# A change to a kernel

A Trainium2 kernel in raw Bass. Each change is traced through the code before it is run; then its result is given, and at the end why.

## The inputs

From the reference program:

~~~python
D_MODEL = 2048
BATCH = 1
SEQ = 256
DEPTH = 1
CTX_LEN = 256
GRID_W = 64
MLA_HEADS = 8
QK_NOPE_DIM = 128
QK_ROPE_DIM = 64
V_HEAD_DIM = 128
Q_LORA_RANK = 512
KV_LORA_RANK = 256
MLA_WIDTH = MLA_HEADS * V_HEAD_DIM
ATTN_SCALE = (QK_NOPE_DIM + QK_ROPE_DIM) ** -0.5
ROPE_BASE = 10000.0
Q_BLOCK = 128
CONV_WIDTH = D_MODEL - MLA_WIDTH
CONV_K = 3
Q_END = Q_LORA_RANK
KV_END = Q_END + KV_LORA_RANK
KR_END = KV_END + QK_ROPE_DIM
IN_COLS = KR_END + 3 * CONV_WIDTH
N_EXPERTS = 32
N_EXPERT_GROUPS = 4
TOPK_GROUPS = 2
TOP_K = 4
EXPERT_FF = 256
SHARED_FF = 512
ROUTED_SCALE = 2.5
N_MOD = 6
NORM_EPS = 1e-6
kernel_name = "hybrid_mla_shortconv_moe_dit_block"
_drawn_inputs = setup_inputs
def setup_inputs(seed: int = 0) -> dict:
    key = jax.random.key(seed)
    ks = jax.random.split(key, 26)
    f32 = jnp.float32
    def nrm(k, shape, s):
        return jax.random.normal(k, shape, f32) * s
    def gain(k, shape):
        return 1.0 + 0.02 * jax.random.normal(k, shape, f32)
    d = D_MODEL
    return {
        "x": nrm(ks[0], (BATCH, SEQ, d), 1.0),
        "c": nrm(ks[1], (BATCH, d), 1.0),
        "ctx": nrm(ks[2], (BATCH, CTX_LEN, d), 1.0),
        "c_ctx": nrm(ks[3], (d,), 1.0),
        "w_mod": nrm(ks[4], (DEPTH, d, N_MOD * d), 0.5 * d ** -0.5),
        "b_mod": nrm(ks[5], (DEPTH, N_MOD * d), 0.02),
        "attn_norm": gain(ks[6], (DEPTH, d)),
        "w_in": nrm(ks[7], (DEPTH, d, IN_COLS), d ** -0.5),
        "q_a_norm": gain(ks[8], (DEPTH, Q_LORA_RANK)),
        "w_q_b": nrm(ks[9], (DEPTH, Q_LORA_RANK, MLA_HEADS * (QK_NOPE_DIM + QK_ROPE_DIM)), Q_LORA_RANK ** -0.5),
        "kv_a_norm": gain(ks[10], (DEPTH, KV_LORA_RANK)),
        "w_kv_b": nrm(ks[11], (DEPTH, KV_LORA_RANK, MLA_HEADS * (QK_NOPE_DIM + V_HEAD_DIM)), KV_LORA_RANK ** -0.5),
        "conv_w": nrm(ks[12], (DEPTH, CONV_K, CONV_WIDTH), CONV_K ** -0.5),
        "o_norm_mla": gain(ks[13], (DEPTH, MLA_WIDTH)),
        "o_norm_conv": gain(ks[14], (DEPTH, CONV_WIDTH)),
        "w_out": nrm(ks[15], (DEPTH, d, d), d ** -0.5),
        "ffn_norm": gain(ks[16], (DEPTH, d)),
        "w_router": nrm(ks[17], (DEPTH, d, N_EXPERTS), d ** -0.5),
        "router_bias": nrm(ks[18], (DEPTH, N_EXPERTS), 0.01),
        "w_exp_gate": nrm(ks[19], (DEPTH, N_EXPERTS, d, EXPERT_FF), d ** -0.5),
        "w_exp_up": nrm(ks[20], (DEPTH, N_EXPERTS, d, EXPERT_FF), d ** -0.5),
        "w_exp_down": nrm(ks[21], (DEPTH, N_EXPERTS, EXPERT_FF, d), EXPERT_FF ** -0.5),
        "w_sh_gate": nrm(ks[22], (DEPTH, d, SHARED_FF), d ** -0.5),
        "w_sh_up": nrm(ks[23], (DEPTH, d, SHARED_FF), d ** -0.5),
        "w_sh_down": nrm(ks[24], (DEPTH, SHARED_FF, d), SHARED_FF ** -0.5),
        "final_norm": gain(ks[25], (d,)),
    }
def setup_inputs(seed=0):
    import zlib
    import numpy as np
    out = dict(_drawn_inputs(seed))
    spreads = {}
    factors = {'attn_norm': 3.251,
     'q_a_norm': 7.341,
     'o_norm_mla': 3.425,
     'o_norm_conv': 3.056,
     'final_norm': 2.717}
    for name, (base, spread) in spreads.items():
        noise = np.random.default_rng([zlib.crc32(name.encode()), seed]).standard_normal(out[name].shape)
        drawn = base * np.exp(spread * noise) if base else spread * noise
        out[name] = __import__('jax').numpy.asarray(drawn.astype(out[name].dtype))
    for name, factor in factors.items():
        out[name] = (out[name] * factor).astype(out[name].dtype)
    return out
~~~

## The kernel

This version passes the check below. Parts that the changes do not touch are left out, as marked.

~~~python
from contextlib import ExitStack
import numpy as np
import concourse.bass as bass
from concourse import mybir
from concourse.alu_op_type import AluOpType as ALU
ACT = mybir.ActivationFunctionType
AX = mybir.AxisListType
F32 = mybir.dt.float32
BF16 = mybir.dt.bfloat16
I32 = mybir.dt.int32
P = 128
D = 2048
T = 256
KC = D // P
HEADS, NOPE, ROPE, VD = 8, 128, 64, 128
QL, KVL = 512, 256
CW = D - HEADS * VD
KR0 = QL + KVL
CONV0 = KR0 + ROPE
NE, NG, FF = 32, 4, 256
EPS = 1e-6
# ... lines 22 to 27 left out
C_ID, C_ONE, C_ROTQ, C_DUP, C_ROTK = 0, 128, 256, 384, 512
# ... lines 29 to 41 left out
PLACE = [2 * s + h for s in (0, 1, 2, 3, 0, 1, 2, 3, 0, 1, 4, 2, 3, 0, 1, 4, 2, 3, 0, 5) for h in range(2)]
# ... lines 43 to 55 left out
V_AN, V_QN, V_KN, V_CW, V_OM, V_OC, V_FN = 0, 16, 20, 22, 46, 54, 62
NVEC = 78
# ... lines 58 to 65 left out
        for half in range(2):
# ... lines 67 to 89 left out
def block_kernel(nc, x, c, ctx_in, c_ctx, w_mod, b_mod, attn_norm, w_in, q_a_norm, w_q_b, kv_a_norm, w_kv_b,
                 conv_w, o_norm_mla, o_norm_conv, w_out, ffn_norm, w_router, router_bias,
                 w_exp_gate, w_exp_up, w_exp_down, w_sh_gate, w_sh_up, w_sh_down, final_norm, consts, out):
    with ExitStack() as stack:
        def sb(name, shape, dt=F32):
            return stack.enter_context(nc.sbuf_tensor(name, shape, dt))
        def sem(name):
            return stack.enter_context(nc.semaphore(name))
# ... lines 98 to 104 left out
        part = sb("part", [P, 2, 512])
        modT = sb("modT", [P, 96, 2])
        csT = sb("csT", [P, KC, 32])
# ... lines 108 to 112 left out
        vrow, brow = vbrow[:, 0:P], vbrow[:, P:2 * P]
        crow = sb("crow", [P, P])
        csil = sb("csil", [32, P])
        vecT = sb("vecT", [P, NVEC])
        bT = sb("bT", [P, 96])
        bT2 = sb("bT2", [P, 2 * KC])
        fnT = sb("fnT", [P, KC])
        amul = sb("amul", [P, KC, 2])
        amul2 = sb("amul2", [P, KC])
        stat = sb("stat", [P, 16])
# ... lines 123 to 131 left out
        tiny = sb("tiny", [P, 160])
# ... lines 133 to 136 left out
        xs = slot[4].rearrange("p (t d) -> p t d", t=2)
# ... lines 138 to 146 left out
        def unit(n):
            at = PLACE[n]
# ... lines 149 to 155 left out
        WI = KR0 + ROPE
        WI_SEM = (2, 1, 0, 5)
        wiq = [slot[s][:, 0:4 * WI].rearrange("p (k n) -> p k n", k=4) for s in WI_SEM]
        early = [buf.rearrange("p (k n) -> p k n", k=4) for buf in
# ... lines 160 to 179 left out
        nT = nreg[:, :].rearrange("p (c t) -> p c t", c=KC)
# ... lines 181 to 201 left out
        yparts.append([yes[:, 3072:3584], yes[:, 3584:4096],
                       csT[:, :, :].rearrange("p c n -> p (c n)").bitcast(BF16)[:, 0:512]])
# ... lines 204 to 207 left out
        homes += [conv[:, 1280:1536], cst[:, C_ROTQ:C_ROTQ + 256], csT[:, 0:8, :].rearrange("p c n -> p (c n)"), yspare[:, :], vbrow[:, :],
                  rtmp[:, 0:256]]
        yfirst = [[homes[3 * n + a].bitcast(BF16) for a in range(3)] for n in range(4)]
        yrest = [part[:, 0, :], part[:, 1, :]]
        slot_weight = tiny[:, 123:124]
# ... lines 213 to 216 left out
        ident, ones = cst[:, C_ID:C_ID + P], cst[:, C_ONE:C_ONE + P]
        cosT, sinT = cst[:, C_COS:C_COS + T], cst[:, C_SIN:C_SIN + T]
        sum4 = cst[:, C_SUM4:C_SUM4 + 32]
        before, iota = cst[:, C_TRI:C_TRI + P], cst[:, C_COS:C_COS + IOTA]
        low = cst[:, C_LOW:C_LOW + NG * NG].rearrange("p (a b) -> p a b", a=NG)
        tie, block_of, expert_of = cst[:, C_TIE:C_TIE + NE], cst[:, C_BLK:C_BLK + 4], cst[:, C_EXP:C_EXP + 1]
        ps = stack.enter_context(nc.psum_tensor("ps", [P, 8, 512], F32))
        LAT_BANKS, CTX_BANKS = (0, 2, 4), (1, 3, 5)
# ... lines 225 to 229 left out
        hsum = tiny[:, 140:148].rearrange("p (t n) -> p t n", t=2)
        finsum = tiny[:, 148:156].rearrange("p (t n) -> p t n", t=2)
        negmax, rowsum, rowmax, inverse = (tiny[:, 32:36], tiny[:, 36:40], tiny[:, 40:44], tiny[:, 44:48])
        small_in, x_in, ctx_ld, router_in, gain_in = (sem("small_in"), sem("x_in"), sem("ctx_ld"), sem("router_in"),
                                                      sem("gain_in"))
        w_full = [sem(f"w_full{s}") for s in range(6)]
# ... lines 236 to 242 stand in the diff
        shift_ready, shift_full, shift_out, nT_shift = (sem("shift_ready"), sem("shift_full"), sem("shift_out"),
                                                        sem("nT_shift"))
        xT_lat, xT_ctx = sem("xT_lat"), sem("xT_ctx")
        squares, xs_ready, amul_ready, xT_full, nT_lat, nT_ctx = (sem("squares"), sem("xs_ready"), sem("amul_ready"),
                                                                  sem("xT_full"), sem("nT_lat"), sem("nT_ctx"))
# ... lines 248 to 284 left out
        mean_sq, root, mean_wide, root_wide = sem("mean_sq"), sem("root"), sem("mean_wide"), sem("root_wide")
# ... lines 286 to 288 left out
        wm = w_mod[0].rearrange("(c p) n -> p c n", p=P)
        wi = w_in[0].rearrange("(c p) n -> p c n", p=P)
# ... lines 291 to 297 left out
        su = w_sh_up[0].rearrange("(q p j) n -> p q j n", q=4, j=4)
        sd = w_sh_down[0].rearrange("(c p) n -> p c n", p=P)
        def k_of(s, k):
            return slot[s].rearrange("p (k n) -> p k n", k=k)
        def by_row(v, n):
# ... lines 303 to 312 stand in the diff
        ATT_GROUP, OUT_GROUP = 16, 20
        ACC_STEPS = (5, 5, 5, 5, 4, 4, 4, 0)
        SUM_IN = {4: 17, 7: 18}
        OUT_SUM_AT = {1: 19, 2: 20, 3: 21, }
# ... lines 317 to 319 left out
        def _(sp):
            sp.dma_start(xres[:, :, :], x[0].rearrange("(t p) d -> p t d", p=P)).then_inc(x_in, 16)
            sp.dma_start(cst[:, :], consts[:, 0:NCONST]).then_inc(cst_in, 16)
            sp.dma_start(crow[0:KC, :], c.rearrange("b (c p) -> (b c) p", p=P)).then_inc(small_in, 16)
            sp.dma_start(crow[KC:2 * KC, :], c_ctx.rearrange("(c p) -> c p", p=P)).then_inc(small_in, 16)
            for at, src in ((V_AN, attn_norm[0]), (V_QN, q_a_norm[0]), (V_KN, kv_a_norm[0]), (V_OM, o_norm_mla[0]),
                            (V_OC, o_norm_conv[0]), (V_FN, ffn_norm[0])):
                n = src.shape[0] // P
                sp.dma_start(vrow[at:at + n, :], src.rearrange("(c p) -> c p", p=P)).then_inc(small_in, 16)
# ... lines 329 to 344 stand in the diff
            def wait_used(j):
                n, q = 2 + j // 4, j % 4
                if q == 3:
                    sp.wait_ge(mod_rows, n + 1)
                else:
                    sp.wait_ge(m_used, 3 * (n - 2) + q + 1)
            def load_early(n):
                for q in range(4):
# ... lines 353 to 355 left out
                    elif j >= 5:
                        sp.wait_ge(mod_rows, 2)
                    elif j == 1:
                        sp.wait_ge(xT_full, KC)
                    sp.dma_start(early[j % 7], mod_block(MOD_ORDER[n], 4 * q, 4)).then_inc(unit_in[j % 7], 16)
            def load_group(n, g, slots_, freed=None):
                for q in range(4):
                    if freed:
                        freed(n, q)
                    sp.dma_start(slots_[q], wm[:, 4 * q:4 * q + 4, bass.ds(g * 512, 512)]).then_inc(m_full[q], 16)
            def freed_by_pe(n, q):
                wait_used((22, 23, 17, 18)[q])
# ... lines 368 to 379 stand in the diff
                sp.dma_start(k_of(s, KC), wi[:, :, bass.ds(col + i * 256, 256)]).then_inc(w_full[s], 16)
            sp.wait_ge(mod_rows, 7)
            load_conv(0, 0, CONV0 + CW)
            load_group(8, 12, mslot, freed_by_pe)
# ... lines 384 to 396 left out
            for at, src in ((bT2[:, 0:KC], b_mod[0, 3 * D:4 * D]), (bT2[:, KC:2 * KC], b_mod[0, 4 * D:5 * D]),
                            (fnT[:, :], ffn_norm[0])):
                sp.dma_start(at.rearrange("p (q j) -> p q j", q=4), src.rearrange("(q p j) -> p q j", q=4, j=4))\
                  .then_inc(cols_in, 16)
            for s in range(2):
                sp.wait_ge(conv_full, 20 + 2 * s)
                sp.dma_start(slot[s][:, 0:3072].rearrange("p (k n) -> p k n", k=4), wq[:, :, 768 * s:768 * s + 768])\
                  .then_inc(w_full[s], 16)
            sp.wait_ge(conv_full, 24)
            sp.dma_start(k_of(2, 2), wkv).then_inc(w_full[2], 16)
            sp.dma_start(wr[:, :, :].rearrange("p (q j) n -> p q (j n)", q=4),
                         w_router[0].rearrange("(q p j) n -> p q (j n)", q=4, j=4)).then_inc(router_in, 16)
            sp.dma_start(rb[:, :], router_bias.to_broadcast([P, NE])).then_inc(router_in, 16)
            def load_out(j):
                (n, half), (s, use) = W_OUT[j], WO_USE[j]
                if j >= 3:
                    sp.wait_ge(wo_full if j % 2 == 0 else wo_half, (j - 3) // 2 + 1)
                sp.dma_start(k_of(s, 8), wo[:, 8 * half:8 * half + 8, 512 * n:512 * n + 512]).then_inc(w_full[s], 16)
            sp.wait_ge(conv_full, 24)
            sp.dma_start(gaB, b_mod[:, 2 * D:3 * D].to_broadcast([P, D])).then_inc(bias_in, 16)
# ... lines 417 to 420 left out
            sp.dma_start(gfB, b_mod[:, 5 * D:6 * D].to_broadcast([P, D])).then_inc(bias_in, 16)
# ... lines 422 to 439 left out
            def load_shared_up(i, src, half):
                s = SH_UP[i][0]
                for q in range(4):
                    sp.dma_start(slot[s][:, 1024 * q:1024 * q + 1024].rearrange("p (j n) -> p j n", j=4),
                                 src[:, q, :, 256 * half:256 * half + 256]).then_inc(w_full[s], 16)
# ... lines 445 to 515 left out
            sp.dma_start(gainB, final_norm.rearrange("(a d) -> a d", a=1).to_broadcast([P, D])).then_inc(gain_in, 16)
            for half in range(2):
                for t, done in ((0, fin_dve), (1, fin_act)):
                    sp.wait_ge(done, 2 * half + 2)
# ... lines 520 to 524 left out
        def _(pool):
            nc.gpsimd.memset(csT[:, :, :], 0.0).then_inc(zeroed, 1)
            nc.gpsimd.memset(upad[:, :, :], 0.0).then_inc(zeroed, 1)
            nc.gpsimd.memset(yspare[:, :], 0.0).then_inc(zeroed, 1)
            nc.gpsimd.memset(tiny[:, 16:30], 0.0).then_inc(zeroed, 1)
            roots = [0]
            def power(v):
                roots[0] += 1
                pool.wait_ge(mean_sq, roots[0])
                nc.gpsimd.tensor_tensor(v, v, cst[:, C_HALF:C_HALF + 1].to_broadcast(list(v.shape)), ALU.pow)\
                    .then_inc(root, 1)
            pool.wait_ge(cst_in, 16)
            power(tiny[:, 8:10])
            power(tiny[:, 10:12])
# ... lines 539 to 556 left out
            power(stat[:, 10:12])
# ... lines 558 to 560 left out
                nc.gpsimd.tensor_tensor(gained[:, 512 * n:512 * n + 512], xres[:, 1, 512 * n:512 * n + 512],
                                        gainB[:, 512 * n:512 * n + 512], ALU.mult).then_inc(fin_gain, 1)
            power(stat[:, 14:16])
        @block.tensor
        def _(pe):
# ... lines 566 to 579 stand in the diff
            def mod_sum(n):
                pe.wait_ge(acc_done, 16 * (n - 8) + 16)
                pe.wait_ge(modT_done, n)
            def mod_sum_cols(n, b):
                mod_sum(n)
                for j in range(4):
                    ins = mm(ps[:, 5, j:j + 1], sorted_part[:, b, 128 * j:128 * j + 128], ones[:, 0:1], True, True)
                ins.then_inc(mod_cols, 1)
            def mod_sum_wide(n):
                mod_sum(n)
                mm(ps[:, 5, :], ones, part[:, n % 2, :], True, True).then_inc(mod_cols, 1)
            def last_sums():
                for n in (22, 23):
                    pe.wait_ge(acc_done, 16 * (n - 8) + 16)
                    mm(ps[:, n - 16, :], ones, part[:, n % 2, :], True, True).then_inc(mod_cols, 1)
            def group_rows(n, bank):
                for k in range(KC):
                    q = k // 4
                    j = 4 * (n - 2) + q
                    if k % 4 == 0:
                        pe.wait_ge(unit_in[j % 7], 16 * (j // 7 + 1 + (j % 7 >= 5)))
                    ins = mm(ps[32 * (k % 4):32 * (k % 4) + 32, bank, :], csT[:, k, :], early[j % 7][:, k % 4, :],
# ... lines 602 to 620 stand in the diff
                        pe.wait_ge(done, j - 2)
                    for k in (2 * j, 2 * j + 1):
                        for t in range(2):
                            at = T * (k % 2) + 128 * t
                            ins = nc.tensor.transpose(ps[:, banks[j % 3], at:at + 128], rows[:, t, 128 * k:128 * k + 128],
# ... lines 626 to 675 stand in the diff
                kv_set(s, 0)
                mod_cols_of(2 * s, 0, 7)
                step_group(2 * s + 1)
                rotary_set(s)
                mod_cols_of(2 * s + 1, 1, 7)
                kv_set(s, 1)
            def shift_products():
                pe.wait_ge(shift_ready, LATE)
                pe.wait_ge(q_sq, 4)
                for bank, at, end in ((2, 0, QL), (3, QL, WI)):
                    for k in range(4 * LATE):
                        ins = mm(ps[32 * (k % 4):32 * (k % 4) + 32, bank, 0:end - at], shift_cols[:, k, :],
                                 wiq[k // 4][:, k % 4, at:end], k < 4, k >= 4 * LATE - 4)
                    ins.then_inc(shift_full, 1)
            def bias_columns():
# ... lines 691 to 693 left out
                mm(ps[0:64, 7, 396:398], shift_rows[:, KR0:WI], sum4[:, 0:2], True, True).then_inc(shift_full, 1)
# ... lines 695 to 703 left out
            def first_conv(ks):
                w = k_of(0, KC)
                for n, k in enumerate(ks):
                    if k < 4 * LATE:
                        pe.wait_ge(nT_shift, k + 1)
                    ins = mm(ps[:, BANKS_C[0], 0:T], w[:, k, 0:128], nT[:, k, 0:T], k == 4 * LATE, k == 4 * LATE - 1)
                if ks[-1] == 4 * LATE - 1:
                    ins.then_inc(conv_full, 1)
            def conv_blocks(i, s, banks, ms=(0, 1)):
                pe.wait_ge(w_full[s], 16 * i + 16 * 3)
                w = k_of(s, KC)
                for m in ms:
                    for k in range(KC):
                        ins = mm(ps[:, banks[m], 0:T], w[:, k, 128 * m:128 * m + 128], nT[:, k, 0:T],
                                 k == 0, k == KC - 1)
                    ins.then_inc(conv_full, 1)
            pe.wait_ge(w_full[0], 16 * 3)
# ... lines 721 to 735 left out
            with pe.Fori(1, 4) as i:
                conv_blocks(i, 0, BANKS_C, (0,))
                pe.wait_ge(modT_done, 2 * i + 8)
# ... lines 739 to 761 left out
            for s in range(2):
                w = slot[s][:, 0:3072].rearrange("p (k h n) -> p k h n", k=4, h=4)
                pe.wait_ge(w_full[s], 16 * USES)
# ... lines 765 to 775 left out
            pe.wait_ge(w_full[2], 16 * USES)
            pe.wait_ge(modT_done, 16)
# ... lines 778 to 835 left out
            for (n, half), (s, use) in zip(W_OUT, WO_USE):
                pe.wait_ge(w_full[s], 16 * use)
# ... lines 838 to 858 left out
                ins.then_inc(wo_full if half == 0 else wo_half, 1)
# ... lines 860 to 866 left out
            pe.wait_ge(modT_done, 22)
# ... lines 868 to 905 left out
            def shared_up(i, m, ks=range(KC)):
                s, use = SH_UP[2 * i + m // 2]
                if ks[0] == 0:
                    if m % 2 == 0:
                        pe.wait_ge(w_full[s], 16 * (use + 3))
# ... lines 911 to 924 left out
            nc.tensor.transpose(ps[:, 6, 0:128], vrow[:, :], ident).then_inc(sort_full, 1)
# ... lines 926 to 1099 left out
        def _(sc):
            def copy(o, i_):
                return nc.scalar.activation(o, i_, ACT.Copy)
            sc.wait_ge(x_in, 16)
            for t in range(2):
                nc.scalar.activation(nreg[:, 2048 * t:2048 * t + 2048], xres[:, t, :], ACT.Square,
                                     accum_out=stat[:, t:t + 1]).then_inc(squares, 1)
# ... lines 1107 to 1113 stand in the diff
                nc.scalar.activation(squared[:, 2048 * t:2048 * t + 2048], ctxs[:, t, :], ACT.Square,
                                     accum_out=stat[:, t + 2:t + 3]).then_inc(squares, 1)
            def rows_out(n, bank, b, first):
                sc.wait_ge(mod_rows, n + 1)
                if not first:
                    sc.wait_ge(mod_cols, n - 1)
# ... lines 1120 to 1136 stand in the diff
                        ins = nc.scalar.activation(nT[:, k, T:2 * T], nT[:, k, T:2 * T], ACT.Identity, bias=modT[:, k, 1:2],
                                                   scale=amul[:, k, 1:2])
                    ins.then_inc(nT_ctx, 1)
            for m in range(4):
                sc.wait_ge(q_full, m + 1)
                copy(q_raw[:, m, :], ps[:, m, 0:T]).then_inc(q_sq, 1)
            for n in (6, 7):
                rows_out(n, 7, n % 2, False)
            for n in range(2):
                sc.wait_ge(shift_full, n + 1)
                at, end, bank = ((0, QL, 2), (QL, WI, 3))[n]
                copy(shift_rows[:, at:end], ps[:, bank, 0:end - at]).then_inc(shift_out, 1)
# ... lines 1149 to 1173 left out
            with sc.Fori(0, 4) as i:
                sc.wait_ge(modT_done, 2 * i + 8)
                for m in range(2):
                    sc.wait_ge(conv_full, 6 * i + m + 1)
                    copy(gcs[:, m, :], ps[:, BANKS_C[m], 0:T]).then_inc(gc_out, 1)
            for j in range(0, 28, 2):
# ... lines 1180 to 1195 left out
                copy(dst, src).then_inc(proj_act, 1)
# ... lines 1197 to 1250 left out
            sc.wait_ge(root, 3)
            sc.wait_ge(mods_ready, 1)
            for n in range(3):
                nc.scalar.activation(by_row(xh[:, 1, 512 * n:512 * n + 512], 128), by_col(xres[:, 1, 512 * n:512 * n + 512]),
                                     ACT.Identity, scale=stat[:, 11:12]).then_inc(xh_act, 1)
# ... lines 1256 to 1264 left out
            copy(part[:, 0, 0:T], ps[:, 4, 0:T]).then_inc(rt_copied, 1)
# ... lines 1266 to 1268 left out
            for t in range(2):
                copy(parts[0][:, t, :], xh[:, t, :]).then_inc(split_act, 1)
            def shared_silu(n):
                sc.wait_ge(sh_gate, n + 1)
                nc.scalar.activation(shS[n], ps[:, n if n < 2 else 2 + n, 0:T], ACT.Silu).then_inc(sh_silu, 1)
            shared_silu(0)
            for t in range(2):
                sc.wait_ge(split_ready, t + 1)
                copy(parts[1][:, t, :], xh[:, t, :]).then_inc(split_act, 1)
# ... lines 1278 to 1285 left out
            def pair_pass(t, ahead=True, first=False, over=False):
# ... lines 1287 to 1291 left out
                nc.scalar.activation(act[:, 0, :], ps[:, 2, 0:FF], ACT.Silu).then_inc(silu_done, 1)
# ... lines 1293 to 1295 left out
                copy(actT[:, :, :].rearrange("p k s -> p (k s)"), ps[:, 3, 256:512]).then_inc(actT_out, 1)
                if ahead:
                    tokens_out(t + 1, 0)
                for n in range(4 if ahead or over else 0):
                    sc.wait_ge(y_gate, 4 * t + (n + 1))
                    copy(yparts_of(t)[n][0], ygate[:, n % 2, :]).then_inc(y_high, 1)
                    sc.wait_ge(y_rest, 4 * t + (n - 3 if over else n + 1))
                    copy(yparts_of(t)[n][1], yrest[n % 2]).then_inc(y_mid, 1)
# ... lines 1304 to 1353 left out
            sc.wait_ge(root, 4)
            for n in range(4):
                sc.wait_ge(fin_gain, n + 1)
                nc.scalar.activation(xres[:, 1, 512 * n:512 * n + 512], gained[:, 512 * n:512 * n + 512], ACT.Identity,
                                     scale=stat[:, 15:16]).then_inc(fin_act, 1)
        @block.vector
        def _(ve):
            V = nc.vector
            steps = [0]
            def link(ins):
                steps[0] += 1
                ins.then_inc(v_step, 1)
                ve.wait_ge(v_step, steps[0])
            roots = [0]
            wide = [0]
            def mean_square_wide(o, i_, n):
                V.tensor_scalar(o, i_, 1.0 / n, EPS, ALU.mult, ALU.add).then_inc(mean_wide, 1)
# ... lines 1371 to 1377 left out
            def rsqrt(o, i_, n):
                V.tensor_scalar(o, i_, 1.0 / n, EPS, ALU.mult, ALU.add).then_inc(mean_sq, 1)
                roots[0] += 1
                ve.wait_ge(root, roots[0])
            ve.wait_ge(squares, 2)
# ... lines 1383 to 1394 stand in the diff
                                ps[:, bank, :].rearrange("p (c q r) -> p c r q", c=4, q=4)[:, :, 0:2, :], AX.X, ALU.add)\
                    .then_inc(modT_done, 1)
            def accumulate(n, b, slots_=mslot, quarters=range(4), ks=range(4), by_feature=False):
                acc = part[:, b, :]
                for q in quarters:
                    if q == ks[0] == 0:
                        ve.wait_ge(mod_cols, n - 1)
                    if ks[0] == 0:
                        ve.wait_ge(m_full[q], 16 * (n - 7))
                    for k in ks:
                        w, scale = slots_[q][:, k, :], csT[:, 4 * q + k, 0:1]
# ... lines 1406 to 1416 left out
            def sum_out(n, g):
                ve.wait_ge(mod_cols, n + 1)
                V.tensor_copy(modT[:, bass.ds(4 * g, 4), 0:1], ps[:, 5, 0:4].unsqueeze(2)).then_inc(modT_done, 1)
            def gate_out(n, bank=5):
                gate, m = (gaB, n - ATT_GROUP) if n < OUT_GROUP else (gfB, n - OUT_GROUP)
                chunk = gate[:, 512 * m:512 * m + 512]
# ... lines 1423 to 1436 stand in the diff
                at = 4 * MOD_ORDER[n]
                link(V.tensor_tensor(modT[:, at:at + 4, :], modT[:, at:at + 4, :],
                                     bT[:, at:at + 4].unsqueeze(2).to_broadcast([P, 4, 2]), ALU.add))
                return V.scalar_tensor_tensor(out=amul[:, at - 16:at - 12, :], in0=modT[:, at:at + 4, :], scalar=1.0,
                                              in1=vecT[:, V_AN + at - 16:V_AN + at - 12].unsqueeze(2).to_broadcast([P, 4, 2]),
                                              op0=ALU.add, op1=ALU.mult)
            def shift_of(n, out_):
                cols_out(n, MOD_ORDER[n], 7)
# ... lines 1445 to 1458 stand in the diff
                    else:
                        ins = V.tensor_scalar(nT[:, k, 0:T], nT[:, k, 0:T], amul[:, k, 0:1], modT[:, k, 0:1], ALU.mult, ALU.add)
                    ins.then_inc(nT_lat, 1)
            for s in range(LATE):
                shift_of(6 + s, shift_cols[:, 4 * s:4 * s + 4, 0:2]).then_inc(shift_ready, 1)
                ve.wait_ge(shift_ready, s + 1)
                ve.wait_ge(mod_rows, 2 * s + 3)
                for k in range(4 * s, 4 * s + 4):
                    V.tensor_scalar(nT[:, k, 0:T], nT[:, k, 0:T], shift_cols[:, k, 0:1], None, ALU.add).then_inc(nT_shift, 1)
            accumulate(8, 0, by_feature=True)
            ve.wait_ge(shift_full, 3)
            V.tensor_copy(tiny[:, 16:28], ps[:, 7, 384:396])
            V.tensor_copy(tiny[0:64, 28:30], ps[0:64, 7, 396:398]).then_inc(shift_ready, 1)
            ve.wait_ge(shift_ready, LATE + 1)
            for m in range(4):
                ve.wait_ge(q_sq, m + 1)
                V.tensor_scalar(qaT[:, m, :], q_raw[:, m, :], in_bias[:, m, 0:1], vecT[:, V_QN + m:V_QN + m + 1], ALU.add, ALU.mult)\
                    .then_inc(q_out, 1)
            def kv_gain(m):
                ve.wait_ge(kv_sq, m + 1)
                for v in range(2):
                    ins = V.tensor_scalar(kvT[:, m, T * v:T * v + T], ps[:, 4 + m, T * v:T * v + T], in_bias[:, 4 + m, v:v + 1],
                                          vecT[:, V_KN + m:V_KN + m + 1], ALU.add, ALU.mult)
# ... lines 1482 to 1487 left out
            mean_square_wide(rowq, ps[:, 7, 0:T], QL)
# ... lines 1489 to 1538 left out
            ve.wait_ge(modT_done, 16)
# ... lines 1540 to 1618 left out
            ve.wait_ge(modT_done, ATT_GROUP + 3)
            for n in range(4):
                for g in ((19, 20), (21,), (22,), (23,))[n]:
                    accumulate(g, g % 2)
                if n == 3:
                    ve.wait_ge(modT_done, OUT_GROUP)
# ... lines 1625 to 1634 left out
            V.tensor_scalar(stat[:, 10:12], stat[:, 8:10], 1.0 / D, EPS, ALU.mult, ALU.add).then_inc(mean_sq, 1)
            roots[0] += 1
            ve.wait_ge(root, roots[0])
            ve.wait_ge(mods_ready, 1)
            for n in range(4):
                V.tensor_scalar(by_row(xh[:, 0, 512 * n:512 * n + 512], 128), by_col(xres[:, 0, 512 * n:512 * n + 512]),
                                stat[:, 10:11], None, ALU.mult).then_inc(xh_ready, 1)
# ... lines 1642 to 1725 left out
            V.tensor_scalar(sums[:, NE:2 * NE], blocks[:, 0:NE], tiny[:, 120:121], None, ALU.mult).then_inc(sort_in, 1)
# ... lines 1727 to 1787 left out
            def pair_pass(t, ahead, last=False, over=False, second=False):
# ... lines 1789 to 1791 left out
                V.tensor_reduce(slot_weight, ps[:, 3, 0:256], AX.X, ALU.add).then_inc(weight_ready, 1)
# ... lines 1793 to 1869 left out
            ve.wait_ge(modT_done, 24)
# ... lines 1871 to 1927 left out
~~~

## The check

Each version is built for the chip and then run in the instruction-level simulator with its race detector on. The run must end, and the outputs must be finite and agree with the reference within bounds. A version can fail by a data race, a semaphore race, a deadlock, NaN or inf, wrong values, a read of memory that it has not written, or a refusal by the build. The simulator fills memory that was never written with NaN and refuses most reads of bytes that still belong to an earlier tile.

## Change 1, to the kernel above

~~~diff
--- before.py
+++ after.py
@@ -236,7 +236,7 @@
         m_full = [sem(f"m_full{s}") for s in range(4)]
         m_used = sem("m_used")
         cst_in = sem("cst_in")
-        zeroed, silu_c, small_T, small_done = sem("zeroed"), sem("silu_c"), sem("small_T"), sem("small_done")
+        zeroed, first_act, first_pe, first_dve = sem("zeroed"), sem("first_act"), sem("first_pe"), sem("first_dve")
         mod_rows, part_full, mod_cols, modT_done = (sem("mod_rows"), sem("part_full"), sem("mod_cols"),
                                                     sem("modT_done"))
         ctxs_ready = sem("ctxs_ready")
@@ -303,10 +303,10 @@
             return v.rearrange("p (j c) -> p j c", c=n)
         def by_col(v):
             return v.rearrange("p (c j) -> p j c", j=4)
-        FIRST = 0
         MOD_ORDER = [4, 5, 6, 2, 7, 3, 0, 1]
         SETS = 4
         LATE = 2
+        W_IN_USE = (1, 2, 2, 2)
         W_OUT = [(n, half) for n in range(4) for half in (1, 0)]
         USES = 7
         WO_USE = [((2, 0, 1)[j % 3], USES + j // 3 + 1) for j in range(len(W_OUT))]
@@ -329,16 +329,14 @@
             sp.dma_start(vrow[V_CW:V_CW + 24, :], conv_w[0].rearrange("k (c p) -> (k c) p", p=P)).then_inc(small_in, 16)
             sp.dma_start(brow[0:96, :], b_mod[0].rearrange("(c p) -> c p", p=P)).then_inc(small_in, 16)
             sp.dma_start(ctxs, ctx_in[0].rearrange("(t p) d -> p t d", p=P)).then_inc(ctx_ld, 16)
-            def load_in(s):
-                for half in range(2 if s == 0 else 1):
-                    ks = slice(2 * half, 2 * half + 2) if s == 0 else slice(0, 4)
-                    sp.dma_start(wiq[s][:, ks, :], wi[:, 4 * s + ks.start:4 * s + ks.stop, 0:WI])\
-                      .then_inc(w_full[WI_SEM[s]], 16)
+            def load_in(s, ks):
+                sp.dma_start(wiq[s][:, ks, :], wi[:, 4 * s + ks.start:4 * s + ks.stop, 0:WI]).then_inc(w_full[WI_SEM[s]], 16)
             def mod_block(g, k, n):
                 return wm[:, k:k + n, g * 512:g * 512 + 512]
-            for s in range(2):
-                sp.dma_start(k_of(s, 8), mod_block(MOD_ORDER[0], 8 * s, 8)).then_inc(w_full[s], 16)
-            load_in(0)
+            for h in range(2):
+                at = MOD_ORDER[0] * 512 + 256 * h
+                sp.dma_start(k_of(h, KC), wm[:, :, at:at + 256]).then_inc(w_full[h], 16)
+                load_in(0, slice(2 * h, 2 * h + 2))
             sp.dma_start(k_of(5, 8), mod_block(MOD_ORDER[1], 0, 8)).then_inc(w_full[5], 16)
             for q in (2, 3):
                 sp.dma_start(early[q + 3], mod_block(MOD_ORDER[1], 4 * q, 4)).then_inc(unit_in[q + 3], 16)
@@ -368,12 +366,12 @@
             def freed_by_dve(n, q):
                 sp.wait_ge(acc_done, 16 * (n - 9) + (4 * q + 4))
             sp.wait_ge(mod_rows, 1)
-            load_in(1)
+            load_in(1, slice(0, 4))
             load_early(2)
-            load_in(2)
+            load_in(2, slice(0, 4))
             load_early(3)
             load_early(4)
-            load_in(3)
+            load_in(3, slice(0, 4))
             for n in (5, 6, 7):
                 load_early(n)
             def load_conv(i, s, col):
@@ -566,14 +564,14 @@
             def mm(o, l, r, start, stop):
                 return nc.tensor.matmul(o, l, r, start=start, stop=stop)
             pe.wait_ge(cst_in, 16)
-            pe.wait_ge(silu_c, 1)
-            nc.tensor.transpose(ps[:, 7, 0:32], csil[:, :], ident[0:32, 0:32])
-            nc.tensor.transpose(ps[:, 7, 64:64 + NVEC], vrow[0:NVEC, :], ident[0:NVEC, 0:NVEC])
-            nc.tensor.transpose(ps[:, 7, 256:352], brow[0:96, :], ident[0:96, 0:96]).then_inc(small_T, 1)
+            def small_columns():
+                pe.wait_ge(first_act, 1)
+                nc.tensor.transpose(ps[:, 7, 0:32], csil[:, :], ident[0:32, 0:32])
+                nc.tensor.transpose(ps[:, 7, 64:64 + NVEC], vrow[0:NVEC, :], ident[0:NVEC, 0:NVEC])
+                nc.tensor.transpose(ps[:, 7, 256:352], brow[0:96, :], ident[0:96, 0:96]).then_inc(first_pe, 1)
             def mod_cols_of(n, b, bank=5):
                 pe.wait_ge(part_full, n + 1)
-                if n is not FIRST:
-                    pe.wait_ge(modT_done, n)
+                pe.wait_ge(modT_done, n)
                 for j in range(4):
                     ins = nc.tensor.transpose(ps[:, bank, 128 * j:128 * j + 128], part[:, b, 128 * j:128 * j + 128], ident)
                 ins.then_inc(mod_cols, 1)
@@ -602,19 +600,26 @@
                              k < 4, k >= 12)
                     if k % 4 == 3:
                         ins.then_inc(m_used if q < 3 else mod_rows, 1)
-            def first_rows(n, k):
-                s = k // 8 if n == 0 else 5
-                if n and k >= 8:
-                    if k % 4 == 0:
+            def half_rows(h):
+                pe.wait_ge(w_full[h], 16)
+                for k in range(KC):
+                    ins = mm(ps[32 * (k % 4):32 * (k % 4) + 32, 7, 256 * h:256 * h + 256], csT[:, k, :], k_of(h, KC)[:, k, :],
+                             k < 4, k >= 12)
+                ins.then_inc(mod_rows if h else first_pe, 1)
+            def half_cols(h):
+                pe.wait_ge(part_full if h else first_act, 2 - h)
+                for j in (2 * h, 2 * h + 1):
+                    ins = nc.tensor.transpose(ps[:, 7, 128 * j:128 * j + 128], part[:, 0, 128 * j:128 * j + 128], ident)
+                ins.then_inc(mod_cols if h else first_pe, 1)
+            def second_rows():
+                for k in range(KC):
+                    if k == 0:
+                        pe.wait_ge(w_full[5], 16)
+                    elif k in (8, 12):
                         pe.wait_ge(unit_in[k // 4 + 3], 16)
-                    w = early[k // 4 + 3][:, k % 4, :]
-                else:
-                    if k % 8 == 0:
-                        pe.wait_ge(w_full[s], 16)
-                    w = k_of(s, 8)[:, k % 8, :]
-                ins = mm(ps[32 * (k % 4):32 * (k % 4) + 32, 7, :], csT[:, k, :], w, k < 4, k >= 12)
-                if k == KC - 1:
-                    ins.then_inc(mod_rows, 1)
+                    w = k_of(5, 8)[:, k, :] if k < 8 else early[k // 4 + 3][:, k % 4, :]
+                    ins = mm(ps[32 * (k % 4):32 * (k % 4) + 32, 7, :], csT[:, k, :], w, k < 4, k >= 12)
+                ins.then_inc(mod_rows, 1)
             def rows_T(rows, done, banks, js):
                 for j in js:
                     if j >= 3:
@@ -626,50 +631,58 @@
                                                       ident)
                     ins.then_inc(xT_full, 1)
             pe.wait_ge(xs_ready, 2)
-            rows_T(xs, xT_lat, LAT_BANKS, range(KC // 2))
-            pe.wait_ge(small_done, 1)
-            for k in range(KC):
-                first_rows(0, k)
+            rows_T(xs, xT_lat, LAT_BANKS, range(4))
+            small_columns()
+            rows_T(xs, xT_lat, LAT_BANKS, range(4, KC // 2))
+            pe.wait_ge(first_dve, 1)
+            half_rows(0)
             pe.wait_ge(ctxs_ready, 2)
             pe.wait_ge(xT_lat, KC // 2)
             rows_T(ctxs, xT_ctx, CTX_BANKS, range(3))
-            mod_cols_of(FIRST, 0, 7)
+            half_cols(0)
             rows_T(ctxs, xT_ctx, CTX_BANKS, range(3, KC // 2))
-            def query_set(s, ms):
-                pe.wait_ge(nT_lat, 4 * s + 4)
-                pe.wait_ge(w_full[WI_SEM[s]], 16 * 2)
+            def query_set(s, ms, ks=range(4)):
+                pe.wait_ge(nT_lat, 4 * s + ks[-1] + 1)
+                pe.wait_ge(w_full[WI_SEM[s]], 32 if s == 0 and ks[-1] == 3 else 16 * W_IN_USE[s])
                 for m in ms:
-                    for k in range(4 * s, 4 * s + 4):
-                        ins = mm(ps[:, m, 0:T], wiq[s][:, k % 4, 128 * m:128 * m + 128], nT[:, k, 0:T],
-                                 k == 0, k == KC - 1)
+                    for k in ks:
+                        ins = mm(ps[:, m, 0:T], wiq[s][:, k, 128 * m:128 * m + 128], nT[:, 4 * s + k, 0:T],
+                                 4 * s + k == 0, 4 * s + k == KC - 1)
                     if s == SETS - 1:
                         ins.then_inc(q_full, 1)
-            def rotary_set(s):
-                for k in range(4 * s, 4 * s + 4):
+            def rotary_set(s, ks=range(4)):
+                pe.wait_ge(nT_ctx, 4 * s + ks[-1] + 1)
+                for k in ks:
                     r = 64 * (k % 2)
-                    ins = mm(ps[r:r + 64, 6, :], wiq[s][:, k % 4, KR0:WI], nT[:, k, :], k < 2, k >= 14)
+                    ins = mm(ps[r:r + 64, 6, :], wiq[s][:, k, KR0:WI], nT[:, 4 * s + k, :], 4 * s + k < 2, 4 * s + k >= 14)
                 if s == SETS - 1:
                     ins.then_inc(kr_full, 1)
-            def kv_set(s, m):
-                pe.wait_ge(nT_ctx, 4 * s + 4)
-                for k in range(4 * s, 4 * s + 4):
-                    ins = mm(ps[:, 4 + m, :], wiq[s][:, k % 4, QL + 128 * m:QL + 128 * m + 128], nT[:, k, :],
-                             k == 0, k == KC - 1)
+            def kv_set(s, m, ks=range(4)):
+                pe.wait_ge(nT_ctx, 4 * s + ks[-1] + 1)
+                for k in ks:
+                    ins = mm(ps[:, 4 + m, :], wiq[s][:, k, QL + 128 * m:QL + 128 * m + 128], nT[:, 4 * s + k, :],
+                             4 * s + k == 0, 4 * s + k == KC - 1)
                 if s == SETS - 1:
                     ins.then_inc(kv_full, 1)
             def step_group(n):
                 pe.wait_ge(modT_done, n)
                 group_rows(n, 7)
-            query_set(0, (0, 2))
+            query_set(0, (0, 2), (0, 1))
             pe.wait_ge(xT_ctx, KC // 2)
-            query_set(0, (1, 3))
+            query_set(0, (1, 3), (0, 1))
+            pe.wait_ge(first_dve, 2)
+            half_rows(1)
+            rotary_set(0, (0, 1))
+            kv_set(0, 0, (0, 1))
+            half_cols(1)
+            kv_set(0, 1, (0, 1))
+            query_set(0, range(4), (2, 3))
             pe.wait_ge(modT_done, 1)
-            for k in range(KC):
-                first_rows(1, k)
-            kv_set(0, 0)
+            second_rows()
+            rotary_set(0, (2, 3))
+            kv_set(0, 0, (2, 3))
             mod_cols_of(1, 1, 7)
-            rotary_set(0)
-            kv_set(0, 1)
+            kv_set(0, 1, (2, 3))
             for s in range(1, SETS):
                 query_set(s, range(4))
                 step_group(2 * s)
@@ -1107,7 +1120,7 @@
             sc.wait_ge(root, 1)
             nc.scalar.activation(xs[:, 1, :], xres[:, 1, :], ACT.Identity, scale=tiny[:, 9:10]).then_inc(xs_ready, 1)
             sc.wait_ge(small_in, 16 * 10)
-            nc.scalar.activation(csil[:, :], crow[0:32, :], ACT.Silu).then_inc(silu_c, 1)
+            nc.scalar.activation(csil[:, :], crow[0:32, :], ACT.Silu).then_inc(first_act, 1)
             sc.wait_ge(ctx_ld, 16)
             squared = kq[:, :].bitcast(BF16)
             for t in range(2):
@@ -1120,17 +1133,21 @@
                 copy(part[:, b, :], ps[:, bank, :]).then_inc(part_full, 1)
             sc.wait_ge(root, 2)
             nc.scalar.activation(ctxs[:, 1, :], ctxs[:, 1, :], ACT.Identity, scale=tiny[:, 11:12]).then_inc(ctxs_ready, 1)
-            rows_out(0, 7, 0, True)
+            sc.wait_ge(first_pe, 2)
+            copy(part[:, 0, 0:256], ps[:, 7, 0:256]).then_inc(first_act, 1)
             for j in range(KC // 2):
                 sc.wait_ge(xT_full, KC // 2 + j + 1)
                 copy(nT[:, 2 * j:2 * j + 2, T:2 * T], ps[:, CTX_BANKS[j % 3], :].rearrange("p (k t) -> p k t", k=2))\
                     .then_inc(xT_ctx, 1)
             sc.wait_ge(xT_ctx, KC // 2)
-            for s in range(SETS):
+            for s, ks in ((0, (0, 1)), (0, (2, 3)), (1, range(4, 8)), (2, range(8, 12)), (3, range(12, 16))):
+                if s == 0 and ks[0] == 2:
+                    sc.wait_ge(mod_rows, 1)
+                    copy(part[:, 0, 256:512], ps[:, 7, 256:512]).then_inc(part_full, 1)
                 for n in ((), (1,), (2, 3), (4, 5))[s]:
                     rows_out(n, 7, n % 2, n == 1)
-                sc.wait_ge(amul_ready, s + 1)
-                for k in range(4 * s, 4 * s + 4):
+                sc.wait_ge(amul_ready, s + 1 + (ks[0] > 0))
+                for k in ks:
                     if s < LATE:
                         ins = nc.scalar.activation(nT[:, k, T:2 * T], nT[:, k, T:2 * T], ACT.Identity, scale=amul[:, k, 1:2])
                     else:
@@ -1383,12 +1400,12 @@
             rsqrt(tiny[:, 8:10], stat[:, 0:2], D)
             V.tensor_scalar(xs[:, 0, :], xres[:, 0, :], tiny[:, 8:9], None, ALU.mult).then_inc(xs_ready, 1)
             ve.wait_ge(zeroed, 4)
-            ve.wait_ge(small_T, 1)
-            for v in range(2):
-                V.tensor_copy(csT[:, :, v:v + 1], ps[:, 7, 16 * v:16 * v + 16].rearrange("p (c a) -> p c a", a=1))
-            V.tensor_copy(vecT[:, :], ps[:, 7, 64:64 + NVEC])
-            V.tensor_copy(bT[:, :], ps[:, 7, 256:352]).then_inc(small_done, 1)
-            ve.wait_ge(small_done, 1)
+            def small_out():
+                ve.wait_ge(first_pe, 1)
+                for v in range(2):
+                    V.tensor_copy(csT[:, :, v:v + 1], ps[:, 7, 16 * v:16 * v + 16].rearrange("p (c a) -> p c a", a=1))
+                V.tensor_copy(vecT[:, :], ps[:, 7, 64:64 + NVEC])
+                V.tensor_copy(bT[:, :], ps[:, 7, 256:352]).then_inc(first_dve, 1)
             def cols_out(n, g, bank=5):
                 ve.wait_ge(mod_cols, n + 1)
                 V.tensor_reduce(modT[:, bass.ds(4 * g, 4), :],
@@ -1423,14 +1440,39 @@
                 ve.wait_ge(bias_in, 32)
                 ve.wait_ge(mod_cols, n + 1)
                 V.tensor_tensor(chunk, chunk, ps[:, bank, :], ALU.add).then_inc(modT_done, 1)
-            for j in range(KC // 2):
-                ve.wait_ge(xT_full, j + 1)
-                V.tensor_copy(nT[:, 2 * j:2 * j + 2, 0:T], ps[:, LAT_BANKS[j % 3], :].rearrange("p (k t) -> p k t", k=2))\
-                    .then_inc(xT_lat, 1)
+            def latent_out(js):
+                for j in js:
+                    ve.wait_ge(xT_full, j + 1)
+                    V.tensor_copy(nT[:, 2 * j:2 * j + 2, 0:T], ps[:, LAT_BANKS[j % 3], :].rearrange("p (k t) -> p k t", k=2))\
+                        .then_inc(xT_lat, 1)
+            latent_out(range(4))
+            small_out()
+            latent_out((4, 5))
             ve.wait_ge(squares, 4)
-            rsqrt(tiny[:, 10:12], stat[:, 2:4], D)
+            V.tensor_scalar(tiny[:, 10:12], stat[:, 2:4], 1.0 / D, EPS, ALU.mult, ALU.add).then_inc(mean_sq, 1)
+            roots[0] += 1
+            latent_out((6, 7))
+            ve.wait_ge(root, roots[0])
             V.tensor_scalar(ctxs[:, 0, :], ctxs[:, 0, :], tiny[:, 10:11], None, ALU.mult).then_inc(ctxs_ready, 1)
             ve.wait_ge(xT_lat, KC // 2)
+            ve.wait_ge(first_dve, 1)
+            def first_scale(h):
+                at, ks = 4 * MOD_ORDER[0] + 2 * h, slice(2 * h, 2 * h + 2)
+                ve.wait_ge(mod_cols if h else first_pe, 1 if h else 3)
+                V.tensor_reduce(modT[:, at:at + 2, :],
+                                ps[:, 7, 256 * h:256 * h + 256].rearrange("p (c q r) -> p c r q", c=2, q=4)[:, :, 0:2, :], AX.X, ALU.add)\
+                    .then_inc(modT_done if h else first_dve, 1)
+                ve.wait_ge(modT_done if h else first_dve, 2 - h)
+                link(V.tensor_tensor(modT[:, at:at + 2, :], modT[:, at:at + 2, :],
+                                     bT[:, at:at + 2].unsqueeze(2).to_broadcast([P, 2, 2]), ALU.add))
+                V.scalar_tensor_tensor(out=amul[:, ks, :], in0=modT[:, at:at + 2, :], scalar=1.0,
+                                       in1=vecT[:, V_AN + 2 * h:V_AN + 2 * h + 2].unsqueeze(2).to_broadcast([P, 2, 2]),
+                                       op0=ALU.add, op1=ALU.mult).then_inc(amul_ready, 1)
+                ve.wait_ge(amul_ready, h + 1)
+                for k in (2 * h, 2 * h + 1):
+                    V.tensor_scalar(nT[:, k, 0:T], nT[:, k, 0:T], amul[:, k, 0:1], None, ALU.mult).then_inc(nT_lat, 1)
+            first_scale(0)
+            first_scale(1)
             def scale_of(n):
                 cols_out(n, MOD_ORDER[n], 7)
                 ve.wait_ge(modT_done, n + 1)
@@ -1445,14 +1487,14 @@
                 ve.wait_ge(modT_done, n + 1)
                 at = 4 * MOD_ORDER[n]
                 return V.tensor_tensor(out_, modT[:, at:at + 4, :], bT[:, at:at + 4].unsqueeze(2).to_broadcast([P, 4, 2]), ALU.add)
-            for s in range(SETS):
+            for s in range(1, SETS):
                 n = (0, 1, 2, 4)[s]
                 if s < LATE:
                     scale_of(n).then_inc(amul_ready, 1)
                 else:
                     link(scale_of(n))
                     shift_of(n + 1, modT[:, 4 * s:4 * s + 4, :]).then_inc(amul_ready, 1)
-                ve.wait_ge(amul_ready, s + 1)
+                ve.wait_ge(amul_ready, s + 2)
                 for k in range(4 * s, 4 * s + 4):
                     if s < LATE:
                         ins = V.tensor_scalar(nT[:, k, 0:T], nT[:, k, 0:T], amul[:, k, 0:1], None, ALU.mult)
~~~

### Trace

1. The hunks in order.
- Semaphores `silu_c, small_T, small_done` become `first_act, first_pe, first_dve`.
- `FIRST` goes; `W_IN_USE = (1, 2, 2, 2)` comes.
- SP: `load_in` takes `ks`. The first modulation group is loaded as two 256-column halves into slots 0 and 1, with the two halves of `wiq[0]` (slot 2, `w_full[2]`) between them. `load_in(1..3)` are respelled.
- PE: new `small_columns`, `half_rows`, `half_cols`, `second_rows` on bank 7. `query_set`, `rotary_set` and `kv_set` take `ks`. The opening order changes.
- ACT: two half copies of `part[:, 0, :]`, and the scale loop is split 2+2 for set 0.
- DVE: `small_out`, `latent_out`, `first_scale`; the set loop starts at 1 and `amul_ready` counts shift by one.

2. Renamed semaphores. `first_act`: Silu gives 1, the copy of `part[:, 0, 0:256]` gives 2, both ACT. `first_pe`: small transposes 1, `half_rows(0)` 2, `half_cols(0)` 3, all PE. `first_dve`: `small_out` 1, first reduce 2, both DVE. Each has one engine as incrementer, in program order, so no wait here has two candidate sources.

3. Bank 7, first half. Does `half_rows(0)` overwrite columns 0:256 before DVE takes them? PE has `pe.wait_ge(first_dve, 1)` before it, and `small_out` increments on its last copy. ACT then copies 0:256 after `first_pe` 2, PE transposes into 0:256 after `first_act` 2, and DVE reduces after `first_pe` 3. The chain is closed, and no two engines are on the bank at once.

4. Bank 7, second half. `half_rows(1)` uses `start` for k<4, one matmul per quadrant, and the Trainium skill's PSUM page says this clears bits over the whole bank in that quadrant. Does that hurt half 0? Half 0 was already reduced: `pe.wait_ge(first_dve, 2)` precedes it, and only bits are cleared, not data. Then `mod_rows` 1, ACT copy to `part[:, 0, 256:512]`, `part_full` 1, `half_cols(1)` waiting `part_full` 1 (`2 - h` = 1), `mod_cols` 1, DVE reduce, `modT_done` 1, then `second_rows` behind `modT_done` 1. Closed. `mod_cols_of(1, 1, 7)` waits `part_full` 2 and `modT_done` 1, which match.

5. Removed and moved waits on DVE. `small_out` no longer waits on its own copies before continuing, but `ve.wait_ge(first_dve, 1)` stands before `first_scale`, so `bT` and `vecT` are complete there. `zeroed` 4 is still waited before the `csT` columns are written. In `first_scale`, the reduce is awaited, the bias add goes through `link`, and `amul_ready` is awaited before `nT` is scaled.

6. Deadlock by hand. PE does four latent transposes (j=3 waits `xT_lat` 1), `small_columns`, then j=4..7 needing up to `xT_lat` 5. DVE does four copies, `small_out`, copies 4 and 5, then waits `squares` 4, which depends on ACT and the context load only. Root 2 comes from Pool after `mean_sq`. ACT does Silu, squares, context row scale, waits `first_pe` 2, then the eight context copies. PE meets `first_dve` 1, then `ctxs_ready` 2; `half_cols(0)` meets `first_act` 2 before the later context transposes. After that `rotary_set(0, (0, 1))` needs `nT_ctx` 2, which ACT gives after `amul_ready` 1; ACT next waits `mod_rows` 1, already issued by PE. `query_set(0, range(4), (2, 3))` needs `nT_lat` 4, which follows `mod_cols` 1. No cycle.

7. Counts. `amul_ready`: 1 and 2 from the halves, 3 for s=1, up to 5 for s=3. ACT waits `s + 1 + (ks[0] > 0)`: 1, 2, 3, 4, 5. DVE waits `s + 2`: 3, 4, 5. These agree. `nT_lat` is 4 after the halves and 16 at the end. `start` falls on index 0 in `query_set` and `kv_set`, indices 0 and 1 in `rotary_set`, and `stop` on the last ones; accumulations run on in banks 0–6 untouched by bank 7.

8. Slot reuse. `load_in(1, ...)` overwrites slot 1 after `mod_rows` 1, whose increment is on the last matmul of `half_rows(1)`; slot 0 was read before that on PE. Slot 5 is reloaded after `load_early(3)`, whose `j >= 5` branch waits `mod_rows` 2, set by `second_rows`. Banks 0 and 2 are free through `xT_lat` 8; banks 1, 3, 4 and 5 through the later `xT_ctx` 8 as well. The reuse is ordered.

9. `w_full[2]`. SP issues, with no wait between them, `load_in(0, slice(0, 2))` and `load_in(0, slice(2, 4))`; both end in `.then_inc(w_full[WI_SEM[s]], 16)` with `WI_SEM[0]` = 2. What does the first reader wait for? `query_set(0, (0, 2), (0, 1))` waits `16 * W_IN_USE[0]` = 16, since `ks[-1]` = 1. Before the change the only wait on that pair was `16 * 2`, the full total.

10. Can 16 be reached without the first DMA having landed? The Trainium skill's DMA page says each participating SDMA engine posts its own +1 and that two DMAs in flight on one semaphore can satisfy the first one's count early. Here each side has a 128-partition outer dimension, so 16 engines. Fifteen +1s from the first and one from an engine already through the second give 16, with one engine's partitions of `wiq[0][:, 0:2, :]` outstanding. Being on the same SP queue does not help: that page denies FIFO completion.

11. Does another wait close it? Before `query_set`, PE waits `cst_in`, `xs_ready`, `first_act`, `first_dve`, `w_full[0]`, `ctxs_ready`, `first_pe`-chained events, `xT_lat`, `xT_ctx` and `nT_lat` 2. None follows from the first `wiq[0]` DMA. `w_full[0]` counts the slot 0 load issued earlier on SP, which says nothing about later DMAs. SP itself never waits between the two. The later 32 comes only with `ks` (2, 3), after `query_set`, `rotary_set` and `kv_set` have read indices 0 and 1.

12. Other pairs of loads: slots 0 and 1 use separate semaphores with one DMA each in flight; `w_full[5]` and `unit_in[5]`, `unit_in[6]` have one each before `second_rows`. Only `w_full[2]` has a partial threshold.

13. Weighing: bank 7, slot reuse, counts and deadlock close. The wait of 16 on `w_full[2]` can be met by increments of either of two unordered DMAs, and it holds structurally whatever the timing. The unordered read of `wiq[0]` behind it is the consequence. Forecast: the race detector reports a semaphore race at that wait.

Verdict before the run: it fails with a semaphore race (chance of passing: 17 in 100).

### Result

The version failed with a semaphore race.

~~~text
SemaphoreRace: PE (I-2195) waits for semaphore $107 w_full2 >= 16, which can be met by SP (I-66) (incremented it to 16) and also by SP (I-68) (incremented it to 32): on hardware the wait may pass after either.
~~~

## Trying a fix

Steps 9 to 11 found this fault: I-66 and I-68 are the two `load_in(0, ...)` DMAs, and I-2195 is the wait of 16 on `w_full[2]`. The second DMA must be ordered after the first one's completion. A wait on SP supplies this and keeps every later total on `w_full[2]`.

~~~diff
--- before.py
+++ after.py
@@ -337,4 +337,6 @@
                 at = MOD_ORDER[0] * 512 + 256 * h
                 sp.dma_start(k_of(h, KC), wm[:, :, at:at + 256]).then_inc(w_full[h], 16)
+                if h:
+                    sp.wait_ge(w_full[WI_SEM[0]], 16)
                 load_in(0, slice(2 * h, 2 * h + 2))
             sp.dma_start(k_of(5, 8), mod_block(MOD_ORDER[1], 0, 8)).then_inc(w_full[5], 16)
~~~

SP issues the second half of `wiq[0]` only after the first has given its full 16, so the value 16 now means one DMA alone, and the wait for 32 still covers both. No total changes. The new wait depends only on a DMA already issued, so it closes no cycle. The remaining risk is a second fault behind the first, in the opening order or in left-out lines; steps 3 to 8 found none. Chance of passing: 86 in 100.

The patched version passed the check.

The run confirms that, with the SP wait in place, the check finds nothing further in this version, which was not run on a chip. The patch cures the fault and gives up an overlap: SP issues neither the second half of `wiq[0]` nor any later load until the first half has landed. "The second DMA must be ordered after the first one's completion" is too strong: a semaphore of its own for one half would also serve.

## Why change 1 failed

The Trainium skill's DMA page gives the deciding rule: completions of unordered DMAs in flight on one semaphore mix, so a wait on that semaphore for less than their full total does not prove that any one has landed. An increment that a wait does not count is safe when it is ordered after the wait or after the increments that the wait counted. The old wait for `16 * 2` counted both loads, which protected these lines.

A chip could be harmed: fifteen increments of the first DMA and one of the second make 16 while one engine's share of `wiq[0][:, 0:2, :]` may be missing. The page reports stale partitions measured from this arithmetic on trn2; this kernel on a chip is not run.

The trace in hindsight. The trace's forecast was right, and steps 9 to 11 decided it. Step 1 says that the two halves of `wiq[0]` are loaded between the two halves of the first modulation group: only the first is, and the second follows the slot 1 load, as the loop over `h` shows; this changes nothing. Step 6 has two false phrases that change nothing. "PE does four latent transposes": `range(4)` gives four groups of 2 x 2, so 16 transposes. "depends on ACT and the context load only": before the context squares ACT also waits `root` 1, which comes from Pool after DVE, and `small_in` 160. Step 8 on slot 5 rests partly on the left-out start of the branch in `load_early`. The message settled the `w_full[2]` doubt and said nothing of bank 7, slot reuse or deadlock. The patched version passed, so the check found no fault in these either, as steps 3 to 8 expected.

To carry over. When a change splits a wait for the total of two DMAs in flight on one semaphore into a partial wait, check that a wait orders those DMAs or that each part has its own semaphore; one issuing queue does not order their completions.
